# A change to a kernel

A Trainium2 kernel in raw Bass. Each change is traced through the code before it is run; then its result is given, and at the end why.

## The inputs

From the reference program:

~~~python
D_MODEL = 1024
BATCH = 1
SEQ = 512
DEPTH = 1
D_INNER = 2 * D_MODEL
SSD_HEAD_DIM = 64
SSD_HEADS = D_INNER // SSD_HEAD_DIM
SSD_GROUPS = 4
SSD_HEADS_PER_GROUP = SSD_HEADS // SSD_GROUPS
SSD_STATE = 128
CONV_WIDTH = 4
CHUNK = 128
XBC_WIDTH = D_INNER + 2 * SSD_GROUPS * SSD_STATE
DT_MIN = 0.001
DT_MAX = 0.1
POOL_WINDOWS = (2, 4, 8, 16)
POOL_GROUPS = len(POOL_WINDOWS)
POOL_WIDTH = D_MODEL
POOL_GROUP_WIDTH = POOL_WIDTH // POOL_GROUPS
N_BRANCHES = 2
D_FF = 4 * D_MODEL
N_MOD = 6
NORM_EPS = 1e-5
IN_SPLITS = (D_INNER,
             D_INNER + XBC_WIDTH,
             D_INNER + XBC_WIDTH + SSD_HEADS,
             D_INNER + XBC_WIDTH + SSD_HEADS + POOL_WIDTH)
IN_COLS = IN_SPLITS[-1] + N_BRANCHES * D_MODEL
ML_H = 4
ML_HD = D_MODEL // 8
ML_W = ML_H * ML_HD
ML_CONV = 4
ML_CHUNK = 64
ATT_H = 8
ATT_KV = 2
ATT_HD = 64
ATT_W = ATT_H * ATT_HD
WINDOW = 128
ATT_BLOCK = WINDOW
ROPE_THETA = 10000.0
MIX_W = ML_W + ATT_W
D_FF_2 = 2816
FFN_CONV = 3
def setup_inputs(seed=0):
    out = dict(first_inputs(seed))
    for name, value in second_inputs(seed + 1).items():
        if name != "x":
            out[name + "_2"] = value
    return out
def setup_inputs(seed=0):
    import zlib
    import numpy as np
    out = dict(_drawn_inputs(seed))
    spreads = {}
    factors = {'b_ada': 2.996,
     'conv_b': 8.0,
     'd_skip': 3.982,
     'ssd_norm_w': 3.702,
     'pre_mix_g_2': 4.133,
     'ml_conv_b_2': 64.0,
     'ml_i_b_2': 200.0,
     'ml_norm_g_2': 7.549,
     'attn_sinks_2': 4.611,
     'attn_norm_g_2': 4.135,
     'post_mix_g_2': 3.939,
     'pre_ffn_g_2': 2.952,
     'ffn_conv_b_2': 7.444,
     'post_ffn_g_2': 3.82}
    for name, (base, spread) in spreads.items():
        noise = np.random.default_rng([zlib.crc32(name.encode()), seed]).standard_normal(out[name].shape)
        drawn = base * np.exp(spread * noise) if base else spread * noise
        out[name] = __import__('jax').numpy.asarray(drawn.astype(out[name].dtype))
    for name, factor in factors.items():
        out[name] = (out[name] * factor).astype(out[name].dtype)
    return out
~~~

## The kernel

This version passes the check below. Parts that the changes do not touch are left out, as marked.

~~~python
from contextlib import ExitStack
import numpy as np
import concourse.bass as bass
from concourse import mybir
F32 = mybir.dt.float32
F32R = mybir.dt.float32r
ALU = mybir.AluOpType
ACT = mybir.ActivationFunctionType
AX_X = mybir.AxisListType.X
P = 128
D_MODEL = 1024
SEQ = 512
# ... lines 13 to 15 left out
HEADS = 32
GROUPS = 4
HG = HEADS // GROUPS
# ... lines 19 to 46 left out
MASKED = -1.0e30
# ... lines 48 to 116 left out
CONSTS = [("ident", P), ("tri", P), ("ones", P), ("band", 2 * P), ("cos", TC * 32), ("sin", TC * 32),
          ("pool_count", 4 * 16), ("slot_of", HG), ("group_of", GROUPS)]
# ... lines 119 to 126 left out
def constants():
# ... lines 128 to 132 left out
    put("ident", p == f)
    put("tri", p <= f)
# ... lines 135 to 137 left out
    put("band", np.where((rel >= 0) & (rel < P), 0.0, MASKED))
# ... lines 139 to 145 left out
    put("slot_of", head % HG == np.arange(HG)[None, :])
    put("group_of", head // HG == np.arange(GROUPS)[None, :])
# ... lines 148 to 167 left out
    before, mid, end = ({u.n: [] for u in units} for _ in range(3))
# ... lines 169 to 259 left out
def build(nc, stream, w_ada, w_ada2, x_in, params_in, consts_in, out):
    units = plan_units()
    before, mid, end, last, order = plan_steps(units)
# ... lines 263 to 284 left out
    with ExitStack() as ctx:
        def alloc(stack, name, shape, dt=F32):
            return stack.enter_context(nc.sbuf_tensor(name, [P] + list(shape), dt))
# ... lines 288 to 296 left out
        cs = alloc(ctx, "cs", [2, KD])
        cst = alloc(ctx, "cst", [2, KD])
        with ExitStack() as s_ada:
            ada_raw = alloc(s_ada, "ada_raw", [2, ADA_COLS])
            ada_acc = alloc(s_ada, "ada_acc", [ADA_COLS])
        seg_first = alloc(ctx, "seg_first", [TC - 1, HG, P], F32R)
        tmp = alloc(ctx, "tmp", [4, SEQ])
        small = alloc(ctx, "small", [64])
        rstd = alloc(ctx, "rstd", [SEQ])
        with ExitStack() as s0:
            ada_first = alloc(s0, "ada_first", [2 * KD, ADA_COLS])
        with ExitStack() as s1:
            xs_tok = alloc(s1, "xs_tok", [2, TC, GW])
            with ExitStack() as s2:
                z = alloc(s2, "z", [TC, GW])
                bc = alloc(s2, "bc", [2, 2, SEQ])
                b_tok = alloc(s2, "b_tok", [2, TC, STATE])
                y_part = alloc(s2, "y_part", [GW])
                y_turned = alloc(s2, "y_turned", [4, P])
                xdt = alloc(s2, "xdt", [3, GW])
                decay = alloc(s2, "decay", [HG, P])
                state = alloc(s2, "state", [GW])
                dt, dta, acs, eacs, edec, cdec, dtt = (alloc(s2, n, [TC, HEADS]) for n in
                                                       ("dt", "dta", "acs", "eacs", "edec", "cdec", "dtt"))
                ss = alloc(s2, "ss", [4])
                sq_out = alloc(s2, "sq_out", [GW])
                yt_hi, yt_lo = (alloc(s2, f"yt_{s}", [4, SEQ], F32R) for s in ("hi", "lo"))
# ... lines 324 to 331 stand in the diff
            f_hi, f_lo = (alloc(s4, n, [FF_HALF, SEQ], F32R) for n in ("f_hi", "f_lo"))
        with ExitStack() as s5:
            qk = alloc(s5, "qk", [8, SEQ])
            v1 = alloc(s5, "v1", [TC, MH, MD + 1])
            k_tok = alloc(s5, "k_tok", [TC, MH, MD])
            og = alloc(s5, "og", [TC, MW])
            hm = alloc(s5, "hm", [TC, MW])
            qa = alloc(s5, "qa", [TC + 1, 4, P])
            ka = alloc(s5, "ka", [SEQ])
            k_rot = alloc(s5, "k_rot", [TC, P])
            va = alloc(s5, "va", [TC, P])
            prob = alloc(s5, "prob", [4, 2 * P])
            prob_t = alloc(s5, "prob_t", [4, 2, P])
            cell = alloc(s5, "cell", [MH, MD + 1])
            quant = alloc(s5, "quant", [SEQ])
            qcol = alloc(s5, "qcol", [TC, P])
            urow = alloc(s5, "urow", [SEQ])
            dec = alloc(s5, "dec", [MH * TC])
            att = alloc(s5, "att", [4, 32])
            decb = alloc(s5, "decb", [MH * TC])
        with ExitStack() as s6:
            g_hi, g_lo = (alloc(s6, n, [G2_HALF, SEQ], F32R) for n in ("g_hi", "g_lo"))
            gel = alloc(s6, "gel", [SEQ])
        with ExitStack() as s7:
            s7.enter_context(nc.sbuf_tensor("skip7", [P, 2 * G2_HALF * SEQ + SEQ], F32))
            ysum = alloc(s7, "ysum", [KD, SEQ])
        main = [ctx.enter_context(nc.psum_tensor(f"main{i}", [P, SEQ], F32)) for i in range(4)]
# ... lines 359 to 369 left out
        (par_in, hi_done, lo_done, unit_done, dve_chain, act_chain, pool_chain, ada_used, conv_a,
         conv_d, conv_t, conv_s, turned, x_ready, ysum_ready, norm_sq, norm_add, norm_rt, norm_tmp,
         norm_hi, norm_lo, cs_t, dt_f, dt_x, dt_e, dt_s, dt_acs, dt_last, seg_e, mix, pre_x, y_ready,
# ... lines 373 to 377 left out
         mod_ready, both_in, ja_t, ja_hi, ja_lo, pre_s, pre_d, at_raw, seg_src, seg_hi, seg_lo, seg_set, seg_l, x_half, sq_half,
         add_half, rt_half, root_half, tmp_half, hi_half, lo_half, id_half, lo_pool,
         y_half, z_mul, x_pool, sq_z, add_first, inv_first, ml_h) = [
            sem(n) for n in (
                "par_in hi_done lo_done unit_done dve_chain act_chain pool_chain ada_used conv_a conv_d "
                "conv_t conv_s turned x_ready ysum_ready norm_sq norm_add norm_rt norm_tmp norm_hi norm_lo "
                "cs_t dt_f dt_x dt_e dt_s dt_acs dt_last seg_e mix pre_x y_ready y_sq y_rs y_norm yt_h yt_t yt_l "
# ... lines 385 to 388 left out
                "ada_ready mod_ready both_in ja_t ja_hi ja_lo pre_s pre_d at_raw seg_src seg_hi seg_lo seg_set seg_l "
# ... lines 390 to 405 left out
        ident, tri, ones = cc("ident"), cc("tri"), cc("ones")
# ... lines 407 to 413 left out
        def each(ap, n):
            return ap.unsqueeze(1).to_broadcast([P, n, ap.shape[1]])
# ... lines 416 to 430 left out
        NORMS = [("x", 0, 0, "h"), ("x", 1, 3, "h"), ("x", 2, 6, "h"), ("x", None, None, "x"),
# ... lines 432 to 537 left out
        def _(pool):
            chain = [0]
            def link(ins):
                chain[0] += 1
                ins.then_inc(pool_chain, 1)
                pool.wait_ge(pool_chain, chain[0])
# ... lines 544 to 553 left out
            def seg_fill(i, n):
                pool.wait_ge(seg_lo, 1)
                link(nc.gpsimd.memset(ss[:, 3:4], 0.0))
                for c in range(TC):
                    ins = nc.gpsimd.tensor_tensor(seg_rhs[c][0:2 * HEADS, :, :], each64(seg_rows[0:2 * HEADS, c, :], HG),
                                                  over64(cc("slot_of")[0:2 * HEADS, :], P), ALU.mult)
                    link(ins)
                pool.sem_inc(seg_set, 1)
            def ssd_scores(i, n):
                g, c = i
                xs = xs_tok[:, g % 2, c, :].rearrange("p (h d) -> p h d", d=HD)
                heads = slice(HG * g, HG * (g + 1))
# ... lines 566 to 581 left out
                times(2, pc("d_skip", HG * g, HG * (g + 1))).then_inc(pre_x, 1)
# ... lines 583 to 652 left out
        def _(pe):
# ... lines 654 to 734 left out
            def spread(i, h):
                bank, full = take(("cross", 5 if i == 4 else i), 2 * h + 1 + (4 if i == 5 else 0))
                pe.wait_ge(root_half, 2 * (i - 1 if i < 3 else i - 2) + h + 1)
                for c in (2 * h, 2 * h + 1):
                    ins = nc.tensor.matmul(bank[:, chunk(c)], r_col[:, c:c + 1].to_broadcast([P, P]), ident, start=True, stop=True)
                ins.then_inc(full, 1)
            def idle(u, n):
                for _ in range(n):
                    nc.tensor.matmul(main[u.job0 % 4][:, 0:P], ident, ident, start=True, stop=True)
# ... lines 744 to 834 left out
            def first_units():
# ... lines 836 to 841 left out
                def idle(n):
                    for _ in range(n):
                        nc.tensor.matmul(main[3][:, 0:P], ident, ident, start=True, stop=True)
# ... lines 845 to 852 left out
                for c in range(TC):
                    ins = nc.tensor.matmul(bank[:, chunk(c)], r_col[:, c:c + 1].to_broadcast([P, P]), ident, start=True, stop=True)
# ... lines 855 to 879 left out
            def dt_turn(i, n):
                bank, full = take(("dt_turn", 0), 0)
                pe.wait_ge(dt_f, 1)
                for c in range(TC):
                    ins = nc.tensor.transpose(bank[:, HEADS * c:HEADS * (c + 1)], sq_out[0:HEADS, chunk(c)], ident[0:HEADS, 0:HEADS])
                ins.then_inc(full, 1)
            def dt_sums(i, n):
                bank, full = take(("dt_sums", 0), 0)
                pe.wait_ge(dt_s, 1)
                for c in range(TC):
                    nc.tensor.matmul(bank[:, HEADS * c:HEADS * (c + 1)], tri, dta[:, c, :], start=True, stop=True)
                for c in range(TC):
                    ins = nc.tensor.matmul(bank[:, P + HEADS * c:P + HEADS * (c + 1)], ones, dta[:, c, :], start=True, stop=True)
                ins.then_inc(full, 1)
            def seg_rows_(i, n):
                bank, full = take(("seg_rows", 0), 0)
                pe.wait_ge(seg_src, 1)
                for c in range(TC):
                    ins = nc.tensor.transpose(bank[:, chunk(c)], seg_left[:, c, :], ident)
                ins.then_inc(full, 1)
            def xs_turn(i, n):
                g, t = i
                bank, full = take(("xs_turn", i), 0)
                cn = conv_at[[u.n for u in conv_units if u.name == f"X{t // 2}"][g], t % 2]
                pe.wait_ge(conv_s, cn + 1)
                for c in range(TC):
                    ins = nc.tensor.transpose(bank[:, chunk(c)], tmp[:, cn % 2, chunk(c)], ident)
                ins.then_inc(full, 1)
            def b_turn(g, n):
                bank, full = take(("b_turn", g), 0)
                cn = conv_at[[u.n for u in conv_units if u.name == "BC"][g], 1]
                pe.wait_ge(conv_s, cn + 1)
                for c in range(TC):
                    ins = nc.tensor.transpose(bank[:, chunk(c)], bc[:, g % 2, 0, chunk(c)], ident)
                ins.then_inc(full, 1)
            def ssd_scores(i, n):
                g, c = i
                pe.wait_ge(dt_acs, 1)
                bank, full = take(("ssd_scores", i), 0)
                nc.tensor.matmul(bank[:, 0:P], bc[:, g % 2, 0, chunk(c)], bc[:, g % 2, 1, chunk(c)],
# ... lines 920 to 932 stand in the diff
                bank, full = take(("ssd_out", i), 1)
                if c:
                    pe.wait_ge(st_ready, n)
                    nc.tensor.matmul(bank[:, :], bc[:, g % 2, 1, chunk(c)], state[:, :], start=True, stop=True).then_inc(full, 1)
                else:
                    nc.tensor.matmul(bank[:, 0:1], ident, ones[:, 0:1], start=True, stop=True).then_inc(full, 1)
                bank, full = take(("ssd_out", i), 2)
                pe.wait_ge(pre_s, n + 1)
                if c < TC - 1:
                    nc.tensor.matmul(bank[:, :], b_tok[:, g % 2, c, :], xdt[:, 1, :], start=True, stop=True).then_inc(full, 1)
                else:
                    nc.tensor.matmul(bank[:, 0:1], ident, ones[:, 0:1], start=True, stop=True).then_inc(full, 1)
                bank, full = take(("ssd_out", i), 0)
                pe.wait_ge(mix, n + 1)
                pe.wait_ge(pre_d, n + 1)
                for k in range(HG):
                    ins = nc.tensor.matmul(bank[:, HD * k:HD * (k + 1)], decay[:, k, :], xdt[:, 0, HD * k:HD * (k + 1)],
                                           start=True, stop=True)
                ins.then_inc(full, 1)
            def ssd_turn(i, n):
                g, c = i
                bank, full = take(("ssd_turn", i), 0)
                pe.wait_ge(y_norm, n + 1)
                for t in range(4):
                    ins = nc.tensor.transpose(bank[:, chunk(t)], z[:, c, chunk(t)], ident)
                ins.then_inc(full, 1)
            def rope_k(i, n):
                bank, full = take(("rope_k", 0), 0)
                pe.wait_ge(rot_ready, TC)
                for c in range(TC):
                    ins = nc.tensor.transpose(bank[:, chunk(c)], k_rot[:, c, :], ident)
                ins.then_inc(full, 1)
            def rope_q(c, n):
                bank, full = take(("rope_q", c), 0)
                pe.wait_ge(rot_ready, TC + c + 1)
                for t in range(4):
                    ins = nc.tensor.transpose(bank[:, chunk(t)], hm[:, c, chunk(t)], ident)
# ... lines 970 to 984 left out
            def att_turn(q, n):
                i = q // 2
                pe.wait_ge(sm_exp, q + 1)
                for b in range(2):
                    bank, full = take(("att_turn", q), b)
                    for j in range(2):
                        for r in range(2):
                            if i == 0 and r == 0:
                                continue
                            ins = nc.tensor.transpose(bank[:, 2 * P * j + P * r:2 * P * j + P * (r + 1)],
                                                      probs[q % 2][:, 2 * b + j, chunk(r)], ident)
# ... lines 996 to 1008 left out
            def ml_columns(i, n):
                pe.wait_ge(mg_s, 1)
                bank, full = take(("ml_columns", 0), 0)
                for c in range(TC):
                    ins = nc.tensor.transpose(bank[:, chunk(c)], quant[:, chunk(c)], ident)
                ins.then_inc(full, 1)
                bank, full = take(("ml_columns", 0), 1)
                for hd in range(MH):
                    ins = nc.tensor.matmul(bank[:, TC * hd:TC * (hd + 1)], ident[0:MH, hd:hd + 1].to_broadcast([MH, P]),
                                           dec[0:MH, 0:TC], start=True, stop=True)
                ins.then_inc(full, 1)
            def k_turn(hd, n):
                bank, full = take(("k_turn", hd), 0)
                pe.wait_ge(conv_s, 24 + 4 + hd + 1)
                for c in range(TC):
                    ins = nc.tensor.transpose(bank[:, chunk(c)], qk[:, 4 + hd, chunk(c)], ident)
                ins.then_inc(full, 1)
            def ml_scores(c, n):
# ... lines 1027 to 1032 left out
                for hd in range(MH):
                    ins = nc.tensor.matmul(bank[:, chunk(hd)], ident[0:MH, hd:hd + 1].to_broadcast([MH, P]),
# ... lines 1035 to 1060 left out
            def att_join(c, n):
                bank, full = take(("att_join", c), 0)
                pe.wait_ge(at_out, c + 1)
                for t in range(4):
                    ins = nc.tensor.transpose(bank[:, chunk(t)], qa[:, c, t, :], ident)
                ins.then_inc(full, 1)
            def join(c, n):
                bank, full = take(("join", c), 0)
                pe.wait_ge(ml_out, c + 1)
                for t in range(MH):
                    ins = nc.tensor.transpose(bank[:, chunk(t)], hm[:, c, chunk(t)], ident)
# ... lines 1072 to 1112 left out
        def _(act):
            chain = [0]
            def link(ins):
                chain[0] += 1
                ins.then_inc(act_chain, 1)
                act.wait_ge(act_chain, chain[0])
# ... lines 1119 to 1129 left out
            def split_hi(u):
# ... lines 1131 to 1136 left out
                for a, b in ((0, min(k, first_part(u))), (first_part(u), k)):
                    if a < b:
                        run_act(hi[:, a:b], raw[:, s, a:b], ACT.Copy).then_inc(hi_done, 1)
            def split_quarter(u, a):
# ... lines 1141 to 1145 left out
                ins = run_act(w_hi[:, s, q * a:q * (a + 1)], raw[:, s, q * a:q * (a + 1)], ACT.Copy)
                if a in (1, 3):
                    ins.then_inc(hi_done, 1)
            def convolve(u, t):
# ... lines 1150 to 1156 left out
                run_act(tmp[:, cn % 2, :], bank[:, :], ACT.Identity, bias=b, scale=w[:, 3:4]).then_inc(conv_a, 1)
# ... lines 1158 to 1166 left out
            def evict(u, t):
# ... lines 1168 to 1170 left out
                elif u.name == "Z1":
# ... lines 1172 to 1175 left out
                    run_act(z[:, t, :], bank[:, :], ACT.Tanh, scale=0.5).then_inc(z_t, 1)
                elif u.name == "U":
# ... lines 1178 to 1180 left out
                    run_act(xs_tok[:, k // 4, k % 4, :], bank[:, :], ACT.Copy).then_inc(free, 1)
                elif u.name == "GS":
# ... lines 1183 to 1186 left out
                    link(run_act(tmp[:, k % 2, :], bank[:, :], ACT.Tanh, scale=0.5))
                    act.sem_inc(gate_t, 1)
                elif u.name == "PW":
                    bank, free = tile(j)
                    run_act(v_hi[:, t, :], bank[:, :], ACT.Copy, scale=pc("pool_scale", t, t + 1)).then_inc(pv_hi, 1)
                elif u.name == "GP":
# ... lines 1193 to 1195 left out
                    run_act(xs_tok[:, k // 4, k % 4, :], bank[:, :], ACT.Tanh, scale=0.5).then_inc(free, 1)
                elif u.name == "BP":
# ... lines 1198 to 1201 left out
                    run_act(p_hi[:, k, :], x[:, k, :], ACT.Copy).then_inc(mx_hi, 1)
# ... lines 1203 to 1214 left out
                elif u.name == "KV":
                    bank, free = tile(j)
                    run_act(va[:, t, :], bank[:, P:2 * P], ACT.Copy).then_inc(kv_ready, 1)
                elif u.name == "V1":
                    bank, free = tile(j)
                    act.wait_ge(col_ready, 1)
                    link(run_act(v1[:, t, :, 0:MD], bank[:, :].rearrange("p (h d) -> p h d", h=MH), ACT.Copy))
                    act.sem_inc(free, 1)
                    act.sem_inc(v_ready, 1)
                elif u.name == "O1":
# ... lines 1225 to 1227 left out
                    link(run_act(og[:, t, :], bank[:, :], ACT.Tanh, scale=0.5))
                    act.sem_inc(free, 1)
                    act.sem_inc(og_t, 1)
                elif u.name == "WO":
                    k = 2 * u.tag + t
                    bank, free = tile(j)
                    link(run_act(ysum[:, k, :], bank[:, :], ACT.Copy))
                    act.sem_inc(free, 1)
                    act.sem_inc(ysum_ready, 1)
                elif u.name == "FU":
# ... lines 1238 to 1243 left out
                    run_act(tmp[:, t, :], bank[:, :], ACT.Identity, bias=pc("ff_conv_b", col, col + 1),
                            scale=pc("ff_conv_w", 3 * col + 2, 3 * col + 3)).then_inc(gel_a, 1)
# ... lines 1246 to 1248 left out
                    else:
# ... lines 1250 to 1252 left out
                        run_act(g_hi[:, i, :], tmp[:, 2 + m % 2, :], ACT.Copy).then_inc(hid2_hi, 1)
                elif u.name == "FD" and u.last and u.tag[0] == 0:
                    k = 2 * u.tag[1] + t
                    bank, free = tile(j)
                    link(run_act(ysum[:, k, :], bank[:, :], ACT.Copy))
# ... lines 1258 to 1266 left out
            def sumsq(item, n):
# ... lines 1268 to 1273 left out
                for k in range(2 * pair, 2 * pair + 2):
# ... lines 1275 to 1284 left out
                    run_act(to, a[:, k, :], ACT.Square,
                            scale=weight_both[:, k:k + 1] if i == 2 else 1.0).then_inc(norm_sq, 1)
            def norm(i, n):
                bank, free = full(("sum3", 0), 0)
                run_act(rstd[:, :], bank[:, :], ACT.Sqrt, bias=NORM_EPS_OF[i], scale=1.0 / D_MODEL).then_inc(norm_rt, 1)
            def first_norm():
# ... lines 1291 to 1298 left out
                link(run_act(root, bank[:, :].rearrange("p (c t) -> p c t", c=TC)[:, :, 0], ACT.Sqrt, bias=NORM_EPS_OF[0],
                             scale=1.0 / D_MODEL))
# ... lines 1301 to 1303 left out
                for c in range(TC):
                    ins = run_act(seg_rhs[c][2 * HEADS:P, :, :], over64(cc("slot_of")[2 * HEADS:P, :], P), ACT.Copy)
                ins.then_inc(seg_set, 1)
# ... lines 1307 to 1312 left out
            def root_half_of(i, h, b):
                bank, free = full(("cross", 5 if i in (4, 5) else i), b)
                c = slice(2 * h, 2 * h + 2)
                run_act(root[:, c], first_columns(bank, h), ACT.Sqrt, bias=NORM_EPS_OF[i], scale=1.0 / D_MODEL).then_inc(rt_half, 1)
# ... lines 1317 to 1321 left out
            def cross5(u, v):
                def square4(k, h):
# ... lines 1324 to 1327 left out
                    link(run_act(ysum[:, k, cols], bank[:, 0:SEQ // 2], ACT.Copy))
# ... lines 1329 to 1381 left out
            def cross(u, v, i):
                def square(k, h):
# ... lines 1384 to 1389 left out
                    run_act(tmp[:, k % 2, cols], x[:, k, cols], ACT.Square,
                            scale=weight_both[:, k:k + 1] if i == 2 else 1.0).then_inc(norm_sq if h else sq_half, 1)
                def root_of(h):
                    bank, free = full(("cross", i), 2 * h)
                    c = slice(2 * h, 2 * h + 2)
                    run_act(root[:, c], first_columns(bank, h), ACT.Sqrt, bias=NORM_EPS_OF[i], scale=1.0 / D_MODEL).then_inc(rt_half, 1)
# ... lines 1396 to 1420 left out
            def dt_gates(i, n):
                act.wait_ge(dt_x, 1)
                link(run_act(cdec[:, 0, :], pc("a_log"), ACT.Exp))
                link(run_act(edec[:, :, :], dt[:, :, :], ACT.Abs))
                link(run_act(edec[:, :, :], edec[:, :, :], ACT.Exp, scale=-1.0))
                run_act(edec[:, :, :], edec[:, :, :], ACT.Ln, bias=ones[:, 0:1]).then_inc(dt_e, 1)
            def dt_sums(i, n):
                bank, free = full(("dt_sums", 0), 0)
                run_act(cdec[:, :, :].rearrange("p c h -> p (c h)"), bank[:, P:2 * P], ACT.Exp).then_inc(dt_e, 1)
                act.wait_ge(dt_acs, 1)
                run_act(eacs[:, :, :], acs[:, :, :], ACT.Exp)
                run_act(edec[:, :, :], edec[:, :, :], ACT.Exp).then_inc(dt_e, 1)
            def seg_rows_(i, n):
                bank, _ = full(("seg_rows", 0), 0)
                run_act(yt_hi[:, 0, :], bank[:, :], ACT.Copy).then_inc(seg_hi, 1)
                act.wait_ge(seg_lo, 1)
                run_act(seg_left[2 * HEADS:P, :, :], seg_rows[2 * HEADS:P, :, :], ACT.Copy)
                link(run_act(seg_left[0:2 * HEADS, :, :], each64(ones[0:2 * HEADS, :], TC), ACT.Copy))
                select(0)
            def select(n):
                g, c = n // TC, n % TC
                run_act(seg_lhs[:, n % 2, :], seg_left[:, c, :], ACT.Copy, scale=cc("group_of", g, g + 1)).then_inc(seg_l, 1)
            def xs_turn(i, n):
                g, t = i
                bank, free = full(("xs_turn", i), 0)
                if g >= 2:
                    act.wait_ge(pre_x, TC * (g - 1))
                link(run_act(xs_tok[:, g % 2, :, P * t:P * (t + 1)], bank[:, :].rearrange("p (c d) -> p c d", c=TC),
                        ACT.Copy))
                act.sem_inc(free, 1)
                act.sem_inc(xs_ready, 1)
            def b_turn(g, n):
                bank, free = full(("b_turn", g), 0)
                if g >= 2:
                    read_by_pe(("ssd_out", (g - 2, TC - 1)), 2)
                link(run_act(b_tok[:, g % 2, :, :], bank[:, :].rearrange("p (c d) -> p c d", c=TC), ACT.Copy))
                act.sem_inc(free, 1)
                act.sem_inc(b_ready, 1)
            def ssd_scores(i, n):
                g, c = i
                if n:
                    read_by_pe(("ssd_out", (g, c - 1) if c else (g - 1, TC - 1)), 0)
                for b in range(2):
                    bank, free = full(("ssd_scores", i), 1 + b)
                    link(run_act(decay[:, 4 * b:4 * b + 4, :], bank[:, :].rearrange("p (h t) -> p h t", h=4), ACT.Exp))
                    act.sem_inc(free, 1)
                act.sem_inc(seg_e, 1)
                if n + 1 < GROUPS * TC:
                    select(n + 1)
                else:
                    ada_load(0)
                    ada_load(1)
            def ssd_out(i, n):
                g, c = i
                act.wait_ge(y_ready, n + 1)
                run_act(sq_out[:, :], z[:, c, :], ACT.Square, accum_out=ss[:, 0:1]).then_inc(y_sq, 1)
            def ssd_norm(i, n):
                g, c = i
                act.wait_ge(y_rs, n + 1)
                run_act(z[:, c, :], z[:, c, :], ACT.Copy, scale=ss[:, 2:3]).then_inc(y_norm, 1)
            def ssd_turn(i, n):
                g, c = i
                act.wait_ge(yt_t, n + 1)
                if c == 0 and g:
                    act.wait_ge(*units_over(unit_at["Y1"][g - 1] + 1))
                run_act(yt_hi[:, :, chunk(c)], y_turned[:, :, :], ACT.Copy).then_inc(yt_h, 1)
            def window(t, n):
                act.wait_ge(win_ready, n + 1)
                run_act(p_hi[:, t, :], tmp[:, win_slot(t), :], ACT.Copy).then_inc(pl_hi, 1)
            def rope_k(i, n):
                bank, free = full(("rope_k", 0), 0)
                link(run_act(ka[:, :], bank[:, :], ACT.Copy))
                act.sem_inc(free, 1)
                act.sem_inc(ka_ready, 1)
            def rope_q(c, n):
                bank, free = full(("rope_q", c), 0)
                link(run_act(qa[:, c + 1, :, :].rearrange("p t d -> p (t d)"), bank[:, :], ACT.Copy))
                act.sem_inc(free, 1)
                act.sem_inc(qa_ready, 1)
            def att_exp(q, n):
# ... lines 1501 to 1503 left out
                for j in range(4):
                    run_act(pr[:, j, ks], pr[:, j, ks], ACT.Exp, bias=st[:, 8 + j:9 + j], accum_out=st[:, 12 + j:13 + j])
                run_act(st[:, 16:20], st[:, 16:20], ACT.Exp).then_inc(sm_exp, 1)
            def att_turn(q, n):
# ... lines 1508 to 1510 left out
                for b in range(2):
                    bank, free = full(("att_turn", q), b)
                    link(run_act(probs_t[q % 2][:, 2 * b:2 * b + 2, rs_:2, :],
                            bank[:, :].rearrange("p (j r t) -> p j r t", j=2, r=2)[:, :, rs_:2, :], ACT.Copy))
# ... lines 1515 to 1521 left out
            def ml_gates(i, n):
                act.wait_ge(mg_x, 1)
                link(run_act(row_e, row_f, ACT.Abs))
                link(run_act(row_e, row_e, ACT.Exp, scale=-1.0))
                run_act(row_e, row_e, ACT.Ln, bias=ones[0:MH, 0:1]).then_inc(mg_e, 1)
            def ml_exp(i, n):
                act.wait_ge(mg_x, 2)
                run_act(quant[32:32 + MH, :], row_t, ACT.Exp)
                run_act(dec[0:MH, 0:TC], row_t.rearrange("p (c t) -> p c t", c=TC)[:, :, P - 1], ACT.Exp)
                run_act(quant[64:64 + MH, :], row_z, ACT.Exp)
                run_act(quant[96:96 + MH, :], row_m, ACT.Exp, scale=-1.0).then_inc(mg_s, 1)
            def k_turn(hd, n):
                act.wait_ge(col_ready, 1)
                bank, free = full(("k_turn", hd), 0)
                link(run_act(k_tok[:, :, hd, :], bank[:, :].rearrange("p (c d) -> p c d", c=TC),
                             ACT.Copy, scale=float(MD) ** -0.5))
                act.sem_inc(free, 1)
                act.sem_inc(dec_ready, 1)
            def ml_scores(c, n):
                act.wait_ge(ml_u, c + 1)
                run_act(tmp[:, 0, :], tmp[:, 0, :], ACT.Exp).then_inc(ml_e, 1)
# ... lines 1543 to 1546 left out
                for hd in range(MH):
                    ins = run_act(flat_vw[:, hd, :], v1[:, c, hd, :], ACT.Copy, scale=qcol[:, c, 64 + hd:65 + hd])
# ... lines 1549 to 1555 left out
                for hd in range(MH):
                    ins = run_act(k_rot[:, hd, :], hm[:, c, chunk(hd)], ACT.Square, accum_out=small[:, hd:hd + 1])
                ins.then_inc(ml_sq, 1)
            def heads(i, n):
                square_heads(TC - 1)
            def att_hi(i, n):
                act.wait_ge(*units_over(unit_at["WO"][0]))
                for c in range(TC):
                    act.wait_ge(ja_t, c + 1)
                    run_act(h_hi[:, 4:8, chunk(c)], att_t[c], ACT.Copy).then_inc(ja_hi, 1)
            def join(c, n):
                act.wait_ge(jn_t, c + 1)
                run_act(h_hi[:, 0:4, chunk(c)], tmp[:, c, :].rearrange("p (t d) -> p t d", t=4), ACT.Copy).then_inc(jn_hi, 1)
            stages = {"norm": norm, "sumsq": sumsq, "ada_load": ada_load, "dt_gates": dt_gates, "dt_sums": dt_sums, "seg_rows": seg_rows_, "xs_turn": xs_turn,
                      "b_turn": b_turn, "ssd_scores": ssd_scores, "ssd_norm": ssd_norm, "ssd_out": ssd_out, "ssd_turn": ssd_turn, "window": window,
                      "rope_k": rope_k, "rope_q": rope_q, "att_exp": att_exp, "att_turn": att_turn, "att_square": att_square,
                      "ml_gates": ml_gates, "ml_exp": ml_exp, "k_turn": k_turn, "ml_scores": ml_scores, "heads": heads, "att_hi": att_hi, "join": join}
            count = {}
            def act_order(step):
                rank = ["ssd_scores", "ssd_norm", "ssd_out", "rope_q", "att_turn", "k_turn", "att_exp"]
                return rank.index(step[0]) if step[0] in rank else len(rank)
            def run(steps):
                for name, item in steps:
                    n = count.get(name, 0)
                    count[name] = n + 1
                    if name in stages:
                        stages[name](item, n)
# ... lines 1583 to 1589 stand in the diff
                if 1 < u.n < len(units) - 1 and u.n - 1 not in crossing:
                    split_hi(units[u.n + 1])
                if u.n in crossing:
                    if u.name == "WO":
                        cross5(u, units[u.n + 1])
                    elif u.name == "FD":
                        cross6(u)
                    else:
                        cross(u, units[u.n + 1], crossing[u.n])
                    continue
                if u.last:
                    for t in range(u.n_tiles // 2):
                        evict(u, t)
                run(sorted(mid[u.n], key=act_order))
                finish_tanh()
                if u.last:
                    for t in range(u.n_tiles // 2, u.n_tiles):
                        evict(u, t)
                run(sorted(end[u.n], key=act_order))
                finish_tanh()
            run(last)
        @block.vector
        def _(dve):
            chain = [0]
            def link(ins):
                chain[0] += 1
                ins.then_inc(dve_chain, 1)
                dve.wait_ge(dve_chain, chain[0])
            stt, tt, ts = nc.vector.scalar_tensor_tensor, nc.vector.tensor_tensor, nc.vector.tensor_scalar
# ... lines 1619 to 1626 left out
            def convolve(u, t):
# ... lines 1628 to 1633 left out
                for d in range(1, CONV_W):
                    ins = stt(acc[:, d:SEQ], bank[:, 0:SEQ - d], w[:, 3 - d:4 - d], acc[:, d:SEQ], ALU.mult, ALU.add)
# ... lines 1636 to 1641 left out
            def finish_silu():
# ... lines 1643 to 1657 left out
                stt(dst, tmp[:, 2 + cn % 2, :], 1.0, acc, ALU.add, ALU.mult).then_inc(conv_s, 1)
            def rope(src, heads, c, a, b):
# ... lines 1660 to 1662 left out
                tt(a.rearrange("p (n d) -> p n d", d=32), v, each(cos, 2 * heads), ALU.mult)
                return tt(b.rearrange("p (n d) -> p n d", d=32), v, each(sin, 2 * heads), ALU.mult)
            def evict(u, t):
# ... lines 1666 to 1673 left out
                elif u.name == "Z1":
                    bank, free = tile(j)
                    dve.wait_ge(z_t, TC * u.tag[0] + t + 1)
                    link(stt(z[:, t, :], z[:, t, :], 1.0, bank[:, :], ALU.add, ALU.mult))
# ... lines 1678 to 1685 left out
                elif u.name == "GS":
# ... lines 1687 to 1689 left out
                    link(stt(x[:, k, :], tmp[:, k % 2, :], 1.0, x[:, k, :], ALU.add, ALU.mult))
                    dve.sem_inc(free, 1)
                    dve.sem_inc(gate_used, 1)
                elif u.name == "PW":
                    bank, free = tile(j)
                    dve.wait_ge(pv_hi, t + 1)
                    link(stt(v_lo[:, t, :], bank[:, :], pc("pool_scale", t, t + 1), v_hi[:, t, :], ALU.mult, ALU.subtract))
                    dve.sem_inc(free, 1)
                    dve.sem_inc(pv_lo, 1)
                elif u.name == "BP":
# ... lines 1700 to 1704 left out
                    link(stt(gate, gate, 1.0, bank[:, :], ALU.add, ALU.mult))
# ... lines 1706 to 1710 left out
                elif u.name == "OUT":
# ... lines 1712 to 1714 left out
                    link(stt(x[:, k, :], bank[:, :], mul[:, 6, k:k + 1], x[:, k, :], ALU.mult, ALU.add))
# ... lines 1716 to 1725 left out
                elif u.name == "DN":
                    k = 2 * u.tag[1] + t
                    bank, free = tile(j)
                    link(stt(x[:, k, :], bank[:, :], mod_at(5)[:, k:k + 1], x[:, k, :], ALU.mult, ALU.add))
# ... lines 1730 to 1754 left out
                elif u.name == "GA":
# ... lines 1756 to 1759 left out
                    ts(row_i, row_i, pc("gate_b", 0, 1)[0:MH, :], None, ALU.add)
                    link(ts(row_f, row_f, pc("gate_b", 1, 2)[0:MH, :], None, ALU.add))
                elif u.name == "FU":
# ... lines 1763 to 1768 left out
                    for d in range(1, FF2_CONV):
                        wt = pc("ff_conv_w", 3 * col + 2 - d, 3 * col + 3 - d)
                        link(stt(acc[:, d:SEQ], bank[:, 0:SEQ - d], wt, acc[:, d:SEQ], ALU.mult, ALU.add))
# ... lines 1772 to 1787 left out
            def add_piece(s, k, src):
                c = cs[:, s // 6, k:k + 1]
                acc = ada_acc[:, :] if s > 1 else ada_first[:, KD * s, :]
                if k == 0:
                    link(ts(acc, src, c, None, ALU.mult))
                else:
                    link(stt(acc, src, c, acc, ALU.mult, ALU.add))
# ... lines 1795 to 1802 left out
            def ada_sum(s, n):
# ... lines 1804 to 1807 left out
                if s in (1, 4, 7, 10):
                    link(stt(mul[:, MULS[s][0], :], mod_at(s), 1.0, pc(MULS[s][1]), ALU.add, ALU.mult))
# ... lines 1810 to 1813 left out
                elif s == 2:
                    link(ts(mul[:, 6, :], mod_at(s), 0.5, None, ALU.mult))
# ... lines 1816 to 1836 left out
            def first_norm():
                spread, free = full(("norm0", 0), 1)
                for k in range(KD + 1):
                    if k < KD:
                        if k >= 4:
                            dve.wait_ge(norm_lo, k - 3)
                        ins = stt(first_slot(k), x[:, k, :], mul[:, 0, k:k + 1], spread[:, :], ALU.mult, ALU.mult)
# ... lines 1844 to 1849 left out
                    if k:
                        dve.wait_ge(norm_hi, k)
                        dve.wait_ge(norm_tmp, k)
                        stt(h_lo[:, k - 1, :], first_slot(k - 1), mod_at(0)[:, k - 1:k], h_hi[:, k - 1, :],
                            ALU.add, ALU.subtract).then_inc(norm_lo, 1)
            def norm(i, n):
# ... lines 1856 to 1858 left out
                for k in range(KD):
                    stt(x[:, k, :], x[:, k, :], pc("norm_final", k, k + 1), rstd[:, :], ALU.mult, ALU.mult).then_inc(x_ready, 1)
# ... lines 1861 to 1873 left out
            def scale_y(m_, k, h, r):
                cols = half_cols[h]
                return stt(ysum[:, k, cols], ysum[:, k, cols], mul[:, m_, k:k + 1], r[:, cols], ALU.mult, ALU.mult)
            def cross5(u, v):
                scale, shift = mul[:, NORMS[5][1], :], mod_at(NORMS[5][2])
                spread = [None, None]
                def product(k, h):
# ... lines 1881 to 1885 left out
                    ins = stt(sweep_bank(h, k), x[:, k, cols], scale[:, k:k + 1], spread[h][0][:, cols], ALU.mult, ALU.mult)
                    ins.then_inc(norm_tmp if h else tmp_half, 1)
                def low(k, h):
# ... lines 1889 to 1891 left out
                    stt(h_lo[:, k, cols], sweep_bank(h, k), shift[:, k:k + 1], h_hi[:, k, cols], ALU.add,
# ... lines 1893 to 1970 left out
            def cross(u, v, i):
                m = split_norms.index(i)
                gate = mul[:, 6, :] if u.name == "OUT" else mod_at(5)
                scale, shift = mul[:, NORMS[i][1], :], mod_at(NORMS[i][2])
                spread = [None, None]
                def evict_half(k, h):
# ... lines 1977 to 1979 left out
                    link(stt(x[:, k, cols], bank[:, 0:SEQ // 2], gate[:, k:k + 1], x[:, k, cols], ALU.mult, ALU.add))
# ... lines 1981 to 1994 left out
                def product(k, h):
# ... lines 1996 to 2001 left out
                    ins = stt(sweep_slot(h, k), x[:, k, cols], scale[:, k:k + 1], spread[h][0][:, cols], ALU.mult, ALU.mult)
# ... lines 2003 to 2008 left out
                def low(k, h):
# ... lines 2010 to 2014 left out
                    stt(h_lo[:, k, cols], sweep_slot(h, k), shift[:, k:k + 1], h_hi[:, k, cols], ALU.add,
# ... lines 2016 to 2047 left out
            def dt_turn(i, n):
                bank, free = full(("dt_turn", 0), 0)
                link(tt(dt[:, :, :], bank[:, 0:TC * HEADS].rearrange("p (c h) -> p c h", c=TC), each(pc("dt_bias"), TC), ALU.add))
                dve.sem_inc(free, 1)
                dve.sem_inc(dt_x, 1)
            def dt_gates(i, n):
                dve.wait_ge(dt_e, 1)
                link(stt(dt[:, :, :], dt[:, :, :], 0.0, edec[:, :, :], ALU.max, ALU.add))
                stt(dta[:, :, :], dt[:, :, :], -1.0, each(cdec[:, 0, :], TC), ALU.mult, ALU.mult).then_inc(dt_s, 1)
            def dt_sums(i, n):
                bank, free = full(("dt_sums", 0), 0)
                dve.wait_ge(dt_e, 2)
                link(nc.vector.tensor_copy(acs[:, :, :].rearrange("p c h -> p (c h)"), bank[:, 0:P]))
                tt(edec[:, :, :].rearrange("p c h -> p (c h)"), bank[:, P:2 * P], acs[:, :, :].rearrange("p c h -> p (c h)"),
                   ALU.subtract).then_inc(dt_acs, 1)
                for a, sign in ((0, 1.0), (2, -1.0)):
                    to = seg_left[:, :, HEADS * a:HEADS * (a + 2)].rearrange("p c (r h) -> p c r h", r=2)
                    ins = ts(to, acs[:, :, :].unsqueeze(2).to_broadcast([P, TC, 2, HEADS]), sign, None, ALU.mult)
                ins.then_inc(seg_src, 1)
                dve.wait_ge(dt_e, 3)
                link(tt(dtt[:, :, :], dt[:, :, :], edec[:, :, :], ALU.mult))
                dve.sem_inc(free, 1)
                dve.sem_inc(dt_last, 1)
            def seg_rows_(i, n):
                bank, free = full(("seg_rows", 0), 0)
                dve.wait_ge(seg_hi, 1)
                for a in (HEADS, 3 * HEADS):
                    rows = yt_hi[a:a + HEADS, 0, :]
                    ins = tt(rows, bank[a:a + HEADS, :], rows, ALU.subtract)
                link(ins)
                dve.sem_inc(free, 1)
                dve.sem_inc(seg_lo, 1)
# ... lines 2080 to 2088 stand in the diff
                heads = slice(HG * g, HG * (g + 1))
                def by_head(ap):
                    return ap.rearrange("p (h d) -> p h d", h=HG)
                bank_o, free_o = full(("ssd_out", i), 1)
                bank_s, free_s = full(("ssd_out", i), 2)
                dve.wait_ge(pre_x, n + 1)
                if c:
                    link(tt(by_head(y_part[:, :]), by_head(bank_o[:, :]), over(eacs[:, c, heads], HD), ALU.mult))
                    dve.sem_inc(free_o, 1)
                    if c < TC - 1:
                        link(tt(by_head(state[:, :]), by_head(state[:, :]), over(cdec[:, c, heads], HD), ALU.mult))
                        link(tt(state[:, :], state[:, :], bank_s[:, :], ALU.add))
                    dve.sem_inc(free_s, 1)
                    dve.sem_inc(st_ready, 1)
                    bank_d, free_d = full(("ssd_out", i), 0)
                    link(tt(y_part[:, :], y_part[:, :], bank_d[:, :], ALU.add))
                    dve.sem_inc(free_d, 1)
                    link(tt(y_part[:, :], y_part[:, :], xdt[:, 2, :], ALU.add))
                else:
                    dve.sem_inc(free_o, 1)
                    link(nc.vector.tensor_copy(state[:, :], bank_s[:, :]))
                    dve.sem_inc(free_s, 1)
                    dve.sem_inc(st_ready, 1)
                    bank_d, free_d = full(("ssd_out", i), 0)
                    link(tt(y_part[:, :], bank_d[:, :], xdt[:, 2, :], ALU.add))
                    dve.sem_inc(free_d, 1)
                dve.sem_inc(ssd_read, 1)
# ... lines 2116 to 2130 left out
            def window(t, n):
# ... lines 2132 to 2147 left out
                link(stt(src[:, 16:SEQ], src[:, 16:SEQ], 1.0 / w, u[:, 16:SEQ], ALU.mult, ALU.subtract))
# ... lines 2149 to 2156 left out
            def att_scores(q, n):
# ... lines 2158 to 2162 left out
                for b in range(2):
                    bank, free = full(("att_scores", q), b)
                    ins = stt(pr[:, 2 * b:2 * b + 2, ks], bank[:, :].rearrange("p (j k) -> p j k", j=2)[:, :, ks],
                              float(AD) ** -0.5, each(cc("band", ks.start, ks.stop), 2), ALU.mult, ALU.add)
# ... lines 2167 to 2170 left out
                ts(st[:, 8:12], st[:, 4:8], -1.0, None, ALU.mult)
# ... lines 2172 to 2184 left out
            def att_norm(i, n):
                dve.wait_ge(at_rs, i + 1)
                o = qa[:, i, :, :].rearrange("p t d -> p (t d)")
                link(ts(o, o, att[:, i % 4, 27:28], None, ALU.mult))
# ... lines 2189 to 2194 left out
            def ml_scan(i, n):
                scan = nc.vector.tensor_tensor_scan
                dve.wait_ge(mg_e, 1)
                link(stt(row_f, row_f, 0.0, row_e, ALU.min, ALU.subtract))
# ... lines 2199 to 2203 left out
                for c in range(TC):
                    m_prev = 0.0 if c == 0 else row_m[:, P * c - 1:P * c]
                    ts(row_t[:, chunk(c)], urow[0:MH, chunk(c)], m_prev, None, ALU.add)
                    ins = ts(row_z[:, chunk(c)], quant[0:MH, chunk(c)], urow[0:MH, P * (c + 1) - 1:P * (c + 1)], None, ALU.add)
# ... lines 2208 to 2220 left out
            def ml_scores(c, n):
                bank_s, free_s = full(("ml_scores", c), 0)
                bank_u, free_u = full(("ml_scores", c), 1)
                for hd in range(MH):
                    ins = ts(tmp[:, 0, chunk(hd)], bank_u[:, chunk(hd)], qcol[:, c, hd:hd + 1], 0.0, ALU.add, ALU.min)
# ... lines 2226 to 2230 left out
                link(stt(pp, pp, float(MD) ** -0.5, each(tri, MH), ALU.mult, ALU.mult))
# ... lines 2232 to 2235 left out
            def ml_out_(c, n):
# ... lines 2237 to 2257 left out
                link(ts(small[:, 12:16], den, -1.0, None, ALU.mult))
# ... lines 2259 to 2277 left out
            def gate_heads(c):
                dve.wait_ge(og_t, c + 1)
                stt(hm[:, c, :], og[:, c, :], 1.0, hm[:, c, :], ALU.add, ALU.mult).then_inc(ml_out, 1)
# ... lines 2281 to 2289 left out
                tt(h_lo[:, 0:4, chunk(c)], tmp[:, c, :].rearrange("p (t d) -> p t d", t=4), h_hi[:, 0:4, chunk(c)],
                   ALU.subtract).then_inc(jn_lo, 1)
            def join(c, n):
                bank, free = full(("join", c), 0)
                link(tt(tmp[:, c, :].rearrange("p (t d) -> p t d", t=4), bank[:, :].rearrange("p (t d) -> p t d", t=4),
                        over(mn_half, P), ALU.mult))
                dve.sem_inc(free, 1)
                dve.sem_inc(jn_t, 1)
                if c:
                    join_lo(c - 1)
            def join_last(i, n):
                join_lo(TC - 1)
            def silu_stage(i, n):
                finish_silu()
            def last_silu(hd, n):
                if hd >= 2:
                    finish_silu()
            stages = {"silu": silu_stage, "k_turn": last_silu, "norm": norm, "sumsq": sumsq, "ada_piece": ada_piece, "ada_sum": ada_sum, "dt_turn": dt_turn, "dt_gates": dt_gates, "dt_sums": dt_sums, "seg_rows": seg_rows_,
                      "ssd_scores": ssd_scores, "ssd_out": ssd_out, "ssd_turn": ssd_turn, "window": window,
                      "window_last": window_last, "att_scores": att_scores, "att_out": att_out, "att_norm": att_norm, "ml_gates": ml_gates,
                      "ml_scan": ml_scan, "ml_columns": ml_columns,
                      "ml_scores": ml_scores, "ml_out": ml_out_, "att_join": att_join, "heads": heads,
                      "join": join, "join_last": join_last}
            count = {}
            def run(steps):
                for name, item in steps:
                    n = count.get(name, 0)
                    count[name] = n + 1
# ... lines 2318 to 2324 stand in the diff
            ts(mb_half, pc("ml_conv_b"), 0.5, None, ALU.mult)
            ts(mn_half, pc("ml_norm"), 0.5, None, ALU.mult)
            nc.vector.memset(nothing, 0.0)
            nc.vector.memset(eps_both, NORM_EPS * RMS_EPS)
            tt(weight_both, pc("norm_final"), pc("norm_final"), ALU.mult).then_inc(both_in, 1)
            dve.wait_ge(cs_t, 1)
            csf = cs[:, :, :].rearrange("p a k -> p (a k)")
            link(stt(csf, cst[:, :, :].rearrange("p a k -> p (a k)"), 1.0, par[:, 0:2 * KD], ALU.add, ALU.mult))
            link(ts(csf, csf, 0.5, None, ALU.mult))
            first_sums()
            for n, s in enumerate((1, 0)):
                ada_sum(s, n)
            first_norm()
            for u in units:
                run(before[u.n])
                if u.n in crossing:
                    if u.name == "WO":
                        cross5(u, units[u.n + 1])
                    elif u.name == "FD":
                        cross6(u)
                    else:
                        cross(u, units[u.n + 1], crossing[u.n])
                    continue
                if u.last:
                    for t in range(u.n_tiles // 2):
                        evict(u, t)
                run(mid[u.n])
                if u.last:
# ... lines 2353 to 2413 left out
~~~

## The check

Each version is built for the chip and then run in the instruction-level simulator with its race detector on. The run must end, and the outputs must be finite and agree with the reference within bounds. A version can fail by a data race, a semaphore race, a deadlock, NaN or inf, wrong values, a read of memory that it has not written, or a refusal by the build. The simulator fills memory that was never written with NaN and refuses most reads of bytes that still belong to an earlier tile. The race detector takes semaphore waits and drains, with what follows from them, as order. Queue order serves between TensorE's matmuls and transposes, except in the row-tile case below; on another engine it does not order a compute instruction's write after an earlier compute instruction's read, whatever the distance. It also counts as data races, when nothing orders them, two engines on one PSUM bank and 32-partition quadrant, reads included; two matmuls from different row tiles of one tiling mode into one bank and quadrant; and two Pool instructions in which different Q7 cores both read or both write the same 16 partitions, the cores being counted from each operand's start partition. A wait on an engine's compute instruction covers its earlier compute instructions. Most reads of SBUF or PSUM bytes last written under another tensor's name are refused, padding included.

## Change 1, to the kernel above

~~~diff
--- before.py
+++ after.py
@@ -324,8 +324,7 @@
                 seg_last = alloc(s2, "seg_last", [HG, P], F32R)
                 seg_left = alloc(s2, "seg_left", [TC, P])
                 seg_lhs = alloc(s2, "seg_lhs", [2, P], F32R)
-                future_r = alloc(s2, "future_r", [P], F32R)
-                ident_r = alloc(s2, "ident_r", [P], F32R)
+                masked = alloc(s2, "masked", [P])
             with ExitStack() as s3:
                 p_hi, p_lo, v_hi, v_lo = (alloc(s3, n, [KD, SEQ], F32R) for n in ("p_hi", "p_lo", "v_hi", "v_lo"))
         with ExitStack() as s4:
@@ -920,13 +919,12 @@
                                  start=True, stop=True).then_inc(full, 1)
                 pe.wait_ge(seg_l, n + 1)
                 if n == 0:
-                    pe.wait_ge(seg_set, 3)
+                    pe.wait_ge(seg_set, 2)
                 for b in range(2):
                     bank, full = take(("ssd_scores", i), 1 + b)
                     by_head = bank[:, :].rearrange("p (h t) -> p h t", h=4)
-                    nc.tensor.matmul(by_head, ident_r[:, :], each(future_r[:, :], 4), start=True, stop=False)
                     nc.tensor.matmul(by_head, seg_lhs[:, n % 2, :], seg_rhs[c][:, 4 * b:4 * b + 4, :],
-                                     start=False, stop=True).then_inc(full, 1)
+                                     start=True, stop=True).then_inc(full, 1)
             def ssd_out(i, n):
                 g, c = i
                 pe.wait_ge(b_ready, g + 1)
@@ -1583,7 +1581,6 @@
             act.wait_ge(par_in, 32)
             run_act(cst[:, :, :].rearrange("p a k -> p (a k)"), par[:, 0:2 * KD],
                     ACT.Tanh, scale=0.5).then_inc(cs_t, 1)
-            run_act(ident_r[:, :], ident, ACT.Copy)
             first_norm()
             for u in units:
                 run(before[u.n])
@@ -2080,9 +2077,10 @@
             def ssd_scores(i, n):
                 g, c = i
                 bank, free = full(("ssd_scores", i), 0)
+                link(tt(masked[:, :], bank[:, 0:P], tri, ALU.mult))
+                dve.sem_inc(free, 1)
                 dve.wait_ge(seg_e, n + 1)
-                link(tt(decay[:, :, :], decay[:, :, :], each(bank[:, 0:P], HG), ALU.mult))
-                dve.sem_inc(free, 1)
+                link(stt(decay[:, :, :], decay[:, :, :], 1.0, each(masked[:, :], HG), ALU.min, ALU.mult))
                 dve.sem_inc(mix, 1)
             def ssd_out(i, n):
                 g, c = i
@@ -2318,7 +2316,6 @@
                     if name in stages:
                         stages[name](item, n)
             dve.wait_ge(par_in, 32)
-            ts(future_r[:, :], tri, -1.0, -MASKED, ALU.add, ALU.mult).then_inc(seg_set, 1)
             ts(cw_half, pc("conv_w"), 0.5, None, ALU.mult)
             ts(cb_half, pc("conv_b"), 0.5, None, ALU.mult)
             ts(mw_half, pc("ml_conv_w"), 0.5, None, ALU.mult)
~~~

### Trace

1. The hunks, in order.
 - Allocations: `future_r` and `ident_r` (two F32R `[P, P]`) go, and `masked` (one F32 `[P, P]`) takes the first of their places, last in `s2`.
 - PE `ssd_scores`: the `seg_set` wait falls from 3 to 2. The matmul from `ident_r`/`future_r` goes, and the `seg_lhs`/`seg_rhs` matmul becomes `start=True, stop=True`.
 - ACT prologue: the copy into `ident_r` goes.
 - DVE `ssd_scores`: a new product of bank 0 with `tri` goes into `masked`. `free` now rises before the `seg_e` wait, and the product with `decay` becomes an stt with `ALU.min` 1.0.
 - DVE prologue: the ts into `future_r` goes, with its `seg_set` increment.

2. Space and place. `s2` held 1024 bytes for the two removed tensors and now holds 512, so the total shrinks. Do bytes of `masked` belong to anything live? Summing `s2` from its base gives z 8192, bc 8192, b_tok 4096, y_part 2048, y_turned 2048, xdt 6144, decay 4096, state 2048, seven gates 3584, ss 16, sq_out 2048, yt pair 16384, seg_last 4096, seg_left 2048 and seg_lhs 1024. That puts `masked` near 66064, exactly where `future_r` stood. `future_r` was written in the prologue and read until the last SSD step, so those bytes were already reserved for that span. Within it the only new name is `masked`, which is written whole, 128 columns on 128 partitions, before its read.

3. Later owners of those bytes. The last reader of that place used to be PE at n = 15; now it is DVE's stt at n = 15. Could a later tensor be written over it too soon? That stt is linked, then `mix` reaches 16, and PE `ssd_out` waits `mix, n + 1` before producing bank 0, which feeds `y_part`, `ssd_turn` and everything after. `decay` is read by that same stt and again afterwards by PE, so `masked` dies no later than its neighbour `decay`.

4. The `seg_set` count. The visible increments are Pool's `pool.sem_inc(seg_set, 1)` after four linked tensor_tensors, ACT's `ins.then_inc(seg_set, 1)` on the last of the four copies into `seg_rhs[c][2 * HEADS:P]`, and formerly DVE's on `future_r`. Three minus one is two. Can 2 be met without both halves of `seg_rhs`? Each remaining contributor adds one, so 2 needs both. ACT's increment sits on the fourth copy and covers the earlier three. Every later trip relies on the n = 0 wait in PE's own stream. Neither under-waiting nor a hang appears here.

5. The wait that carried `ident_r`. Its copy preceded ACT's increment on the same queue and was ordered by it. Its only printed reader was the removed matmul, and `future_r` likewise had only that reader. The copy carried no increment, so no chain count shifts. In the DVE prologue the ts carried only `seg_set`, and the following `ts(cw_half, ...)` used no result of it.

6. PE accumulation. Before, the mask matmul opened the group and the second added to it. Does the remaining matmul overwrite cleanly? It has `start=True` and covers all 4 × 128 = 512 fp32 columns of its bank, so stale sums are not added. The Trainium skill's page on PSUM says a first matmul clears the bits over the bank and overwrites. `seg_lhs` and `seg_rhs` are the F32R operands they were, and `then_inc(full, 1)` still rises once per bank.

7. DVE trips. At n = 0, `full` gives bank 0 after the B–C matmul. `tt(masked, bank[:, 0:P], tri)` reads one PSUM and one SBUF tensor, which VectorE may do, and writes SBUF. The link waits on `dve_chain`, then `free` rises and `seg_e >= 1` is awaited. The stt reads `decay` as [P, 8, 128], scalar 1.0, and `each(masked, 8)` as [P, 8, 128] with a zero step: both SBUF, same start partition, in-place output at equal positions. At n = 7 the write of `masked` follows the linked stt of n = 6, so the write after read is ordered; n = 15 repeats this. The read of `masked` follows its linked write, as the same-engine read-after-write warning in the Trainium skill's VectorE page requires.

8. The early `free`. Can PE overwrite bank 0 while it is read? `free` rises only after the linked tt, and the stt reads `masked` rather than the bank. ACT reads only indexes 1 and 2. DVE now may read index 0 while PE writes or ACT reads 1 and 2. Are these distinct banks? PE takes all three in one stage and formerly DVE released index 0 only after `seg_e`, which follows 1 and 2. A shared bank would have stopped PE in the passing kernel, so they are distinct. Whether `free` is one semaphore per bank stands in omitted lines; the printed lines show no mixing of counts.

9. `decay` between engines. ACT writes it, then `seg_e`; DVE waits n + 1, multiplies, links, then raises `mix`; PE waits `mix`. ACT's next Exp waits `read_by_pe(("ssd_out", ...), 0)`, which follows that read. The new order leaves this cycle unchanged.

10. Orientation. The score matmul gives out[s, t] with partition s from B and column t from C. `tri` is `p <= f`, so it keeps s <= t. The removed bias was `(tri - 1) * 1e30` through an identity, so it struck out s > t. The same set is removed.

11. Values without the bias. For s <= t the exponent is acs[t] − acs[s], not positive since `dta` is negative, so Exp is at most about 1 and min with 1.0 changes only rounding. For s > t the exponent is positive, up to a chunk's sum of |dta|. Could that pass 88 and give inf? With 127 steps, a dt near 0.1 and a large exp(a_log), it can. Then min(inf, 1.0) is 1.0, and 1.0 times a `masked` entry of 0 is 0. The min is op0, applied before the multiply, so inf × 0 never occurs. No NaN source is seen: the matmul's inputs are finite and the exponent is a finite difference.

12. An inf in `decay` itself. It lives between ACT's Exp and the stt, in a buffer read only by that stt before being overwritten. The check as stated asks for finite outputs, and those entries never reach PE. Whether the simulator objects to a non-finite intermediate is not settled by the printed lines, and neither is the size of `a_log`. This is a residual risk.

13. Weighing. No race, count error or illegal operand was found. The riskiest new access is the stt on `decay` holding possibly infinite entries; `ALU.min` against 1.0 ahead of the multiply closes it. The runner-up is the early release of bank 0, closed by the link before `dve.sem_inc(free, 1)`. The forecast is a pass, with the transient inf as the main doubt.

Verdict before the run: it passes the check (chance of passing: 82 in 100).

### Result

The version produced NaN or inf.

~~~text
NonfiniteError: dt.float32@auxB_set:[[512, 128], [1, 512]]_acted has 37 nonfinite elements, 0.05645751953125%
~~~

## Trying a fix

Steps 11 and 12 found it: `_acted` names an activation result over 128 partitions by 512 columns, one `ssd_scores` bank through `ACT.Exp`. Of 65536 elements, 37 are nonfinite, before DVE's `ALU.min`. The removed `future_r` matmul had prevented this, so Exp's argument must be bounded first.

~~~diff
--- before.py
+++ after.py
@@ -1461,5 +1461,7 @@
                 for b in range(2):
                     bank, free = full(("ssd_scores", i), 1 + b)
-                    link(run_act(decay[:, 4 * b:4 * b + 4, :], bank[:, :].rearrange("p (h t) -> p h t", h=4), ACT.Exp))
+                    part = decay[:, 4 * b:4 * b + 4, :]
+                    link(run_act(part, bank[:, :].rearrange("p (h t) -> p h t", h=4), ACT.Abs))
+                    link(run_act(part, part, ACT.Exp, scale=-1.0))
                     act.sem_inc(free, 1)
                 act.sem_inc(seg_e, 1)
~~~

Kept entries have exponents at or below zero, so exp(-|x|) equals exp(x); discarded entries stay finite and meet a zero in `masked`. The Abs is linked before the in-place Exp, and `free` and `seg_e` still follow both. No space changes; `act_chain` gains 32 counted increments. `dt_gates` already uses Abs and Exp with scale -1.0. The remaining risk is a rounding difference or a second fault in the DVE order, judged small. Chance of passing: 90 in 100.

The patched version passed the check.

The run confirms that bounding Exp's argument with `ACT.Abs` removes the refusal; no second fault shows, and the patched version was not run on a chip. The patch cures the overflow itself and keeps the whole change. It adds one linked ACT pass per bank, leaves `ALU.min` redundant, and still raises `free` after the Exp, although the bank is last read by the Abs.

## Why change 1 failed

The deciding rule comes from the message: a nonfinite activation result is refused where it arises, so a min or a zero multiplied in on DVE comes too late. Before the change, the mask matmul put (tri − 1) × 1e30 on every entry with s > t, so that `ACT.Exp` gave 0 there.

On a chip harm is unlikely (not run): min(inf, 1.0) is 1.0, times 0 is 0, so `decay` reaches PE clean.

The trace in hindsight. Steps 11 and 12 held the cause and let it go. Step 11 judged only what follows the Exp: "min(inf, 1.0) is 1.0". Step 12 read the check as one on outputs, but the check also lists "NaN or inf" among the failures without limiting it to outputs, which can cover an Exp result. Given that, the positive exponent was the finding, not a residual risk. Step 13's claim that `ALU.min` against 1.0 ahead of the multiply "closes it" was therefore false: it guards the product, not the Exp result.

Step 11's "dt near 0.1" has only `DT_MAX = 0.1` behind it; dt is a softplus of a projection plus bias, and no printed line caps it there. How `a_log` is drawn is not printed, so before the run the overflow was possible rather than certain. The sum in step 2 recounts to 66064, and the order found in steps 7 and 9 holds in the patched version too.

To carry over. When a mask moves from before an Exp to after it and an unmasked exponent can be large enough to overflow, bound that exponent before the Exp is taken. A min or a zero multiplied in later does not help where the checker refuses an inf on the way.
